# A change to a kernel

A Trainium2 kernel in raw Bass. Each change is traced through the code before it is run; then its result is given, and at the end why.

## The inputs

From the reference program:

~~~python
D_MODEL = 1024
BATCH = 1
SEQ = 512
DEPTH = 1
GRID_W = 64
CTX_LEN = 256
SSD_EXPAND = 2
D_INNER = SSD_EXPAND * D_MODEL
SSD_HEADDIM = 64
SSD_HEADS = D_INNER // SSD_HEADDIM
SSD_GROUPS = 4
SSD_STATE = 128
SSD_CONV = 5
SSD_CHUNK = 128
D_BC = SSD_GROUPS * SSD_STATE
D_XBC = D_INNER + 2 * D_BC
POOL_WINDOWS = (2, 4, 8, 16)
POOL_WIDTH = D_MODEL
POOL_GROUPS = len(POOL_WINDOWS)
POOL_GROUP_DIM = POOL_WIDTH // POOL_GROUPS
IN_SPLITS = (D_INNER, D_INNER + D_XBC, D_INNER + D_XBC + 2 * SSD_HEADS,
             D_INNER + D_XBC + 2 * SSD_HEADS + POOL_WIDTH)
IN_COLS = IN_SPLITS[-1] + 2 * D_MODEL
MOE_GROUPS = 4
MOE_EXPERTS_PER_GROUP = 8
MOE_EXPERTS = MOE_GROUPS * MOE_EXPERTS_PER_GROUP
MOE_TOP_K = 2
D_EXPERT = 512
MOE_BLOCK = 256
DEEPNORM_ALPHA = (2.0 * DEPTH) ** 0.25
DEEPNORM_BETA = (8.0 * DEPTH) ** -0.25
NORM_EPS = 1e-5
HEAD_DIM = 64
ATTN_HEADS = 8
ATTN_WIDTH = ATTN_HEADS * HEAD_DIM
ROPE_DIM = HEAD_DIM // 4
ROPE_THETA = 500000.0
HG_HEADS = 4
def setup_inputs(seed=0):
    out = dict(first_inputs(seed))
    for name, value in second_inputs(seed + 1).items():
        if name != "x":
            out[name + "_2"] = value
    return out
def setup_inputs(seed=0):
    import zlib
    import numpy as np
    out = dict(_drawn_inputs(seed))
    spreads = {}
    factors = {'ctx': 3.192,
     'conv_b': 4.468,
     'd_skip': 3.529,
     'b_router_group': 4.961,
     'b_router_expert': 6.749,
     'ffn1_norm_2': 5.463,
     'mix_norm_2': 3.493,
     'q_norm_2': 8.0,
     'k_norm_2': 8.0,
     'hg_out_norm_2': 7.486,
     'ffn2_norm_2': 7.761}
    for name, (base, spread) in spreads.items():
        noise = np.random.default_rng([zlib.crc32(name.encode()), seed]).standard_normal(out[name].shape)
        drawn = base * np.exp(spread * noise) if base else spread * noise
        out[name] = __import__('jax').numpy.asarray(drawn.astype(out[name].dtype))
    for name, factor in factors.items():
        out[name] = (out[name] * factor).astype(out[name].dtype)
    return out
~~~

## The kernel

This version passes the check below. Parts that the changes do not touch are left out, as marked.

~~~python
from contextlib import ExitStack
import numpy as np
import concourse.bass as bass
from concourse import mybir
F32 = mybir.dt.float32
FR = mybir.dt.float32r
I32 = mybir.dt.int32
U32 = mybir.dt.uint32
ALU = mybir.AluOpType
ACT = mybir.ActivationFunctionType
AX = mybir.AxisListType
ALPHA = 2.0 ** 0.25
# ... lines 13 to 43 left out
for _name in ("ident", "ones", "o1024", "o2048", "hb", "o128", "triU", "triL", "sU", "sL", "mF", "psw",
# ... lines 45 to 71 left out
    def next(self, key=None):
        self.n += self.step
        if key is not None:
            self.at[key] = self.n
        return self.sem, self.step
    def mark(self, key):
        self.at[key] = self.n
    def when(self, key):
        return self.sem, self.counted.get(key, 1)
# ... lines 81 to 85 left out
    def wait_ge(self, sem, value):
        if value > self.passed.get(sem.name, 0):
            self.e.wait_ge(sem, value)
            self.passed[sem.name] = value
class Banks:
    def __init__(self, banks, counted):
        self.banks, self.counted = banks, counted
        self.free = [(i, None, None) for i in range(len(banks))]
        self.of = {}
    def take(self, pe, key):
        i, signal, done = self.free.pop(0)
        if signal is not None:
            pe.wait_ge(*signal.when(done))
        self.of[key] = i
        return self.banks[i]
    def give(self, key, signal, done):
        self.free.append((self.of[key], signal, done))
# ... lines 103 to 123 left out
        self.slot, self.before, self.half, self.half_before = [], [], [], []
# ... lines 125 to 185 left out
    def __init__(self, nc, small, source, slots, at, halves, loads, hi_made, lo_made, pe_out, kept=False):
        self.nc, self.small, self.source, self.slots, self.halves = nc, small, source, slots, halves
        self.loads, self.w_hi, self.w_lo, self.pe_out = loads, hi_made, lo_made, pe_out
        self.at, self.before, had = at, [], {}
# ... lines 190 to 270 left out
        self.place, self.before, self.opened, self.numbers = {}, {}, {}, {}
# ... lines 272 to 311 left out
    def __init__(self, pe_out, dve_out, act_out, gathered, scattered, kept=None):
        self.kept = kept
        self.pe_out, self.dve_out, self.act_out = pe_out, dve_out, act_out
# ... lines 315 to 322 left out
        self.loads, self.w_hi, self.w_lo, self.pe_out = loads, w_hi, w_lo, pe_out
# ... lines 324 to 329 left out
    def take(self, pe, *key, kind="split"):
        n = self.n
        self.n += 1
        self.events.append(("take", key, kind))
        slot, half = (self.plan.slot[n], self.plan.half[n]) if self.plan.keys else (0, 0)
        shape = resolve(self.I, key).shape
        w = shape[1] * shape[2]
        if kind == "raw":
            pe.wait_ge(*self.loads[slot].when(n))
            return Tile(n, key, self.raw(slot, shape), None)
        pe.wait_ge(*(self.w_hi if kind == "whole" else self.w_lo).when(n))
        return Tile(n, key, *(self.halves[:, half, j, 0:w].rearrange("p (a b) -> p a b", a=shape[1]) for j in range(2)))
# ... lines 342 to 388 left out
        raw = self.quads.raw(*key[:2], BLOCK_OF[key[2]]) if kind == "quad" else self.slots[self.plan.slot[n]][:, 0:w]
        return self.halves[:, h, 0, 0:w], self.halves[:, h, 1, 0:w], raw
    def end(self, key, taken):
        if not self.plan.keys:
            return 0
        if key[0] == "back":
            return self.plan.backs[key[1]]
        return (self.plan.taken if taken else self.plan.done)[key]
    def upto(self, key):
        return self.plan.index[key] + 1 if self.plan.keys else 0
    def hi(self, act, *key, taken=False, itself=False):
        while self.hi_made < (self.upto(key) if itself else self.end(key, taken)):
            n = self.hi_made
            self.hi_made += 1
            if self.plan.keys[n][1] == "raw":
                continue
            hi, _lo, raw = self.views(n)
            if self.plan.keys[n][1] == "quad":
                self.quads.ready(act, *self.plan.keys[n][0])
            else:
                act.wait_ge(*self.loads[self.plan.slot[n]].when(n))
            if self.plan.half_before[n] is not None:
                act.wait_ge(*self.pe_out.when(("used", self.plan.half_before[n])))
            self.nc.scalar.activation(hi, raw, ACT.Copy).then_inc(*self.w_hi.next(n))
    def lo(self, dve, *key, taken=False, itself=False):
        while self.lo_made < (self.upto(key) if itself else self.end(key, taken)):
            n = self.lo_made
            self.lo_made += 1
            if self.plan.keys[n][1] not in ("split", "quad"):
                continue
            hi, lo, raw = self.views(n)
            dve.wait_ge(*self.w_hi.when(n))
            self.nc.vector.tensor_tensor(lo, raw, hi.bitcast(F32), ALU.subtract).then_inc(*self.w_lo.next(n))
def build(nc, I, outT, counted):
    first = counted is None
    counted = counted or {}
    made = {}
    ctx = ExitStack()
    with ctx:
        def sem(name):
            return ctx.enter_context(nc.semaphore(name))
        def signal(name, step=1):
            made[name] = Signal(sem(name), counted.get(name, {}), step)
            return made[name]
        psum = Banks([ctx.enter_context(nc.psum_tensor(f"bank{i}", [128, 512], F32)) for i in range(8)],
                     counted.get("banks", {}))
        pe, dve, act, pool, sp = (Engine(e) for e in (nc.tensor, nc.vector, nc.scalar, nc.gpsimd, nc.sync))
        pe_out, dve_out, act_out, pool_out = (signal(n) for n in ("pe_out", "dve_out", "act_out", "pool_out"))
        w_hi, w_lo = signal("w_hi"), signal("w_lo")
        w_load = [signal(f"w_load{i}", 16) for i in range(NRAW)]
        w_early = [signal(f"w_early{i}", 16) for i in range(NMORE)]
        x_load = [signal(f"x_load{i}", 16) for i in range(8 + NPAIR)]
# ... lines 441 to 446 stand in the diff
        spilled = [signal(f"spilled{i}", 16) for i in range(2)]
        z_in = [signal(f"z_in{i}", 16) for i in range(2)]
        yz_out = [signal(f"yz_out{i}", 16) for i in range(2)]
        fetched = [signal(f"fetched{i}", 16) for i in range(4)]
        h2_out, tables_in, scattered, result_out = (signal(n, 16) for n in ("h2_out", "tables_in", "scattered", "result_out"))
        counts_in = signal("counts_in", 16)
        yz_in = [signal(f"yz_in{i}", 16) for i in range(6)]
        gathered = [signal(f"gathered{i}", 16) for i in range(2)]
        y_in = [signal(f"y_in{i}", 16) for i in range(4)]
        arena = ctx.enter_context(nc.sbuf_tensor("arena", [128, WORDS], F32))
        base = nc.sbuf_base - 4 * WORDS
        at = [0]
        def place(name, shape, dt=F32, off=None):
            w = 1
            for x in shape[1:]:
                w *= x
            o_ = at[0] if off is None else off
            w = (w + 7) // 8 * 8
            if off is None:
                at[0] += w
            assert o_ + w <= WORDS, (name, o_ + w)
            return nc.alloc_sbuf_tensor_at(name, shape, dt, offset=base + 4 * o_)
        cur = [0]
        def here(name, shape, dt=F32):
            w = 1
            for x in shape[1:]:
                w *= x
            t_ = place(name, shape, dt, off=cur[0])
            cur[0] += (w + 7) // 8 * 8
            return t_
        def phase(start):
            cur[0] = start
        ZD = nc.dram_tensor("z_scratch", (16, 128, 512), F32, kind="Internal").ap()
        GD = nc.dram_tensor("g_scratch", (16, 128, 512), F32, kind="Internal").ap()
        UD = nc.dram_tensor("u_scratch", (4, 128, 4, 256), F32, kind="Internal").ap()
        YZD = nc.dram_tensor("yz_scratch", (16, 128, 512), F32, kind="Internal").ap()
        H2 = nc.dram_tensor("h2_scratch", (512, 1024), F32, kind="Internal").ap()
        YD = nc.dram_tensor("y_scratch", (1024, 1024), F32, kind="Internal").ap()
        H2_BY_HALF = H2.rearrange("(i p) (h n) -> p i h n", p=128, h=2)
        H2_HALVES, YD_HALVES = (t.rearrange("r (h n) -> (r h) n", h=2) for t in (H2, YD))
        raw = place("raw", [128, NRAW, 1024])
        HLB = place("HLB", [128, NHL, 2, 1024], FR)
        km = place("km", [128, NKM])
        pc = place("pc", [128, NPC])
        pr = place("pr", [128, NPR])
        HT_AT = at[0]
        HTh = place("HTh", [128, 8, 512], FR)
        HTl = place("HTl", [128, 8, 512], FR)
        mod = place("mod", [128, 48, 2])
        sm = place("sm", [128, 80])
        wk = place("wk", [128, 4, 2])
# ... lines 498 to 507 left out
        TMP = [place(f"tmp{i}", [128, 512]) for i in range(6)]
# ... lines 509 to 573 left out
        YLs = here("YLs", [128, SPARE, 512], FR)
        phase(AT + 8192)
        MGs = here("MGs", [128, 4, 2, 512], FR)
        phase(AT)
        MGt = here("MGt", [128, 4, 2, 512], FR)
        MG = [(MGs if k < 4 else MGt)[:, k % 4, :, :] for k in range(8)]
        phase(W1 + 2048)
        HR = here("HR", [128, 4, 1024])
        rt = here("rt", [128, 5500])
        LGT = here("LGT", [36, 512])
        assert cur[0] <= AT + 8192
        phase(W1)
        XGh, XGl = (here("XG" + p, [128, 8, 128], FR) for p in "hl")
        XG = [here(f"XG{i}", [128, 1024]) for i in range(2)]
        YO = [here(f"YO{i}", [128, 1024]) for i in range(2)]
        pairs = [here("pair2", [128, 2048])]
        EARLY_YI = cur[0]
        GT = here("GT", [128, 512])
        GTh, GTl = (here("GT" + p, [128, 4, 128], FR) for p in "hl")
        pairs.append(here("pair3", [128, 2048]))
        assert cur[0] <= AT + 8192
        phase(AT + 8192)
        pairs = [here(f"pair{i}", [128, 2048]) for i in range(2)] + pairs
        XGs = place("XGs", [128, 4, 128], off=W1)[:, :, :]
        GTs_last = XG[0][:, 0:256].rearrange("p (k n) -> p k n", k=2)
        GTs = place("GTs", [128, 2, 128], off=EARLY_YI + 512)[:, :, :]
        ht_pairs = [place(f"ht_pair{i}", [128, 2048], off=HT_AT + 2048 * i) for i in range(4)]
        tmp_pair = place("tmp_pair", [128, 2048], off=TMP_AT + 1024)
        dec_pair = place("dec_pair", [128, 2048], off=DEC)
        phase(W1)
        YI = here("YI", [128, 4, 2, 1024])
        assert cur[0] == EARLY_YI
        phase(W1)
        FA = here("FA", [128, 6, 2, 512], FR)
        FAh, FAl = FA[:, :, 0, :], FA[:, :, 1, :]
        TTh = here("TTh", [128, 3, 4, 256], FR)
        TTl = here("TTl", [128, 3, 4, 256], FR)
        quad_slots = [here(f"quad{i}", [128, 1024])[:, :] for i in range(4)]
        quad_slots += [place(f"quad{i}", [128, 1024], off=DEC + 1024 * (i - 4))[:, :] for i in (4, 5)]
        BS = place("BS", [128, 8, 512], off=W1 + 2048)
        phase(W1)
        HV = here("HV", [128, 4, 512])
        MX = here("MX", [128, 8, 512])
        RST = here("RST", [128, 512])
        AT2 = cur[0]
        QT = here("QT", [128, 4, 512])
        KT = here("KT", [128, 4, 512])
        VV = here("VV", [128, 4, 512])
        AL = here("AL", [128, 1280])
        CS = here("CS", [128, 2, 512])
        PT = [here(f"PT{i}", [128, 4, 128]) for i in range(2)]
# ... lines 625 to 630 stand in the diff
        assert cur[0] <= DEC_END
        phase(DEC)
        RC = here("RC", [128, 4, 512])
        assert cur[0] <= DEC_END
        phase(DEC)
        PICK = here("PICK", [128, 512], FR)
        YOh, YOl = (here("YO" + p, [128, 8, 128], FR) for p in "hl")
        assert cur[0] <= DEC_END
        phase(DEC)
        IDR = here("IDR", [128, 384], FR)
        SHIFT = [IDR[:, 128:384], IDR[:, 0:256]]
        ZZ = here("ZZ", [128, 8, 64])
        RR = here("RR", [128, 1024])
        MU_STD = here("MU_STD", [128, 512])
        assert cur[0] <= DEC_END
        QS = [EX, GG]
        QD, KD, KW, FF = TMP[2][:, :], TMP[3][:, :], TMP[4][:, :], TMP[5][:, :]
        KWT = RA[:, :].rearrange("p (t n) -> p t n", t=4)
        REC = SQ[:, :]
        SS = [CS[:, i // 4, (i % 4) * 128:(i % 4 + 1) * 128] for i in range(8)]
        phase(AT2)
        MXh = here("MXh", [128, 8, 512], FR)
        MXl = here("MXl", [128, 8, 512], FR)
        ro = [0]
        def rc(*shape):
            w = 1
            for x in shape:
                w *= x
            v = rt[:, ro[0]:ro[0] + w]
            ro[0] += w
            assert ro[0] <= 5500
            if len(shape) == 2:
                return v.rearrange("p (a b) -> p a b", a=shape[0])
            if len(shape) == 3:
                return v.rearrange("p (a b c) -> p a b c", a=shape[0], b=shape[1])
            return v
        lg, g8, gm, m32, lm, vm = rc(4, 36), rc(4, 8), rc(4, 8), rc(4, 32), rc(4, 32), rc(4, 8)
        OH, ohs, ga, ex, wt = rc(4, 2, 32), rc(4, 32), rc(4, 1), rc(4, 2), rc(4, 8)
        cnt, ove, send, sst, t32, eid, rk = rc(32), rc(32), rc(32), rc(32), rc(32), rc(NOV + 1), rc(4, 32)
        X, Y_, Q, R1, BL = rc(4, 2), rc(4, 2), rc(4, 2), rc(4, 2), rc(4, 2)
        PRD = rc(4, 2, 32)
        earlier = rc(5, 32)
        LE = rc(NOV, 32)
        SBA = rc(8, 128)
        SBB = rc(8, 2, NBLK)
        fl = rc(2, NBLK)
        em = rc(2, NBLK)
        SBW = rc(8, NBLK)
        GWB = rc(128)[0:36, :]
        bgv, slv, pbi, hi15, bgs, dia, tsl, esl = (rc(32) for _i in range(8))
        hn, scol, SL = rc(1), rc(1), rc(4, 2)
# ... lines 682 to 695 left out
        mm, transpose = nc.tensor.matmul, nc.tensor.transpose
# ... lines 697 to 699 left out
        def K(name, w=128, p=128):
            return km[0:p, KM[name]:KM[name] + w]
# ... lines 702 to 715 left out
        def prod(bank, parts, start=True, stop=True, ready=None):
# ... lines 717 to 724 left out
        def feature(bank, w, xh, xl, k0=0, n=8, **kw):
# ... lines 726 to 836 left out
        def pe_turn(key, srcs, signal, ready=None):
# ... lines 838 to 843 left out
            psum.give(key, signal, key)
# ... lines 845 to 1454 left out
            for c in range(3):
                ended(c, begun[c], products(c, begun[c], range(n - 2, n), start=False))
            for c in range(3, 8):
                w = ring.take(pe, w2, c, WIDE * chunk)
                psum.take(pe, (w2, chunk, c))
                ended(c, w, products(c, w, range(n)))
            pe_out.mark(("down", name, chunk))
        def pe_ffn(name, w1, w3, w2, q, between=None):
            if between:
                pe_ffn_first(name, w1, w3, between)
                pe_rms(name, dve_out)
            for f in range(2 if between else 0, 2 * PLAIN[q]):
                for w_ in (w1, w3):
                    w = ring.take(pe, w_, f)
                    bank = psum.take(pe, (w_, 0, f))
                    for ks in (range(4), range(4, 8)):
                        ins = prod(bank[:, :], [(w.hi[:, k, :], w.lo[:, k, :], HTh[:, k, :], HTl[:, k, :]) for k in ks],
                                   start=(ks[0] == 0), stop=(ks[-1] == 7),
                                   ready=[] if between else [dve_out.when((name, k)) for k in ks])
                    ins.then_inc(*pe_out.next((w_, 0, f)))
                    ring.done(w)
                psum.give((w1, 0, f), dve_out, ("t", name, f))
                psum.give((w3, 0, f), dve_out, ("g", name, f))
                if f == 0:
                    pe_rms(name)
            for chunk in range(4):
                for p in CHUNKS[chunk]:
                    if p >= PLAIN[q]:
                        pe_pair(name, q, p)
                pe_down(name, w2, chunk)
        def pe_qk():
            for n in range(10):
                if n < 8:
                    w = ring.take(pe, "w2in", n)
                    bank = psum.take(pe, ("qk", n))
                    feature(bank[:, :], w, HTh, HTl, ready=[dve_out.when(("nm", k)) for k in range(8)]).then_inc(
                        *pe_out.next(("qk", n)))
                    ring.done(w)
                    psum.give(("qk", n), dve_out, ("qs", n))
                if n == 0:
                    pe_rms("nm")
                if n == 1:
                    bank = psum.take(pe, "rtok")
                    pe.wait_ge(*act_out.when(("rs", "nm")))
                    for i in range(4):
                        ins = mm(bank[:, 2 * i:2 * i + 2], RN[:, cols(i)], K("ident", 2), start=True, stop=True)
                    ins.then_inc(*pe_out.next("rtok"))
                    psum.give("rtok", act_out, "rtok")
                if 0 <= n - 1 < 8:
                    m = n - 1
                    bank = psum.take(pe, ("qksum", m))
# ... lines 1506 to 1518 stand in the diff
                for c in range(2):
                    ws = [ring.take(pe, nm, c, a) for a in range(2)]
                    for i in range(4):
                        bank = psum.take(pe, (nm, c, i))
                        prod(bank[:, 0:256], [(HTh[:, k, cols(i)], HTl[:, k, cols(i)], ws[k // 4].hi[:, k % 4, :],
                                               ws[k // 4].lo[:, k % 4, :]) for k in range(8)]).then_inc(
                            *pe_out.next((nm, c, i)))
                        if i == 3:
                            ring.done(ws[0])
                            ring.done(ws[1])
                        psum.give((nm, c, i), act_out, (nm, c, i))
                        if i % 2:
                            yield
        BETWEEN = {2: 2, 7: 1, 8: 1}
        CYCLE = (4, 3, 4, 3, 4, 3, 3)
        def pe_projections():
            for h in range(4):
                for name, c in (("f", 12), ("q", 8), ("g", 16)):
                    w = ring.take(pe, "w2in", c + h)
                    bank = psum.take(pe, (name, h))
                    for k in range(8):
                        ins = prod(bank[:, :], [(w.hi[:, k, :], w.lo[:, k, :], HTh[:, k, :], HTl[:, k, :])],
                                   start=(k == 0), stop=(k == 7))
                        if k == 7:
                            ins.then_inc(*pe_out.next((name, h)))
                            ring.done(w)
                        yield
        EARLY_ROWS = (0, 1, 2, 4, 5, 6)
        EARLY_OUT = 3
        def pe_out_early():
            ws = []
            for c in range(EARLY_OUT):
                w = ring.take(pe, "wo2", c)
                ws.append(w)
                bank = psum.take(pe, ("wo2", c))
                for k in EARLY_ROWS:
                    pe.wait_ge(*act_out.when(("mxe", k)))
                    mm(bank[:, :], w.hi[:, k, :], HTh[:, k, :], start=(k == 0), stop=False)
                    mm(bank[:, :], w.lo[:, k, :], HTh[:, k, :], start=False, stop=False)
                    yield
            for k in EARLY_ROWS:
                for c in range(EARLY_OUT):
                    pe.wait_ge(*dve_out.when(("mxe", k)))
                    mm(psum[("wo2", c)][:, :], ws[c].hi[:, k, :], HTl[:, k, :], start=False, stop=False)
            for k in (3, 7):
                for c in range(EARLY_OUT):
                    ins = prod(psum[("wo2", c)][:, :], [(ws[c].hi[:, k, :], ws[c].lo[:, k, :], HTh[:, k, :], HTl[:, k, :])],
                               start=False, stop=(k == 7), ready=[dve_out.when(("mxe", k))])
                    if k == 7:
                        ins.then_inc(*pe_out.next(("wo2", c)))
                        ring.done(ws[c])
# ... lines 1570 to 1620 left out
        def pe_mix():
# ... lines 1622 to 1631 left out
            for n in range(34):
# ... lines 1633 to 1641 left out
                if 0 <= n - 1 < 32:
# ... lines 1643 to 1648 left out
                    for k in range(m % 4 + 1):
                        ins = transpose(bank[:, cols(k)], PB[m % 3][:, cols(k)], K("ident"))
# ... lines 1651 to 2189 left out
            activation(GATE[f % 2][:, :], GATE[f % 2][:, :], ACT.Silu).then_inc(*act_out.next(("silu", name, f)))
        def act_pair(name, w2, q, p, behind):
            first = p == CHUNKS[p // 3][0]
            act.wait_ge(*pe_out.when((q, p, "a11")))
            if behind:
                act.wait_ge(*dve_out.when(("u2", q, p - 1)))
            elif p >= 3:
                act.wait_ge(*dve_out.when((w2, p // 3 - 1, 7)))
            activation(SNAP[:, :], psum[(q, p, "x")][:, :], ACT.Copy).then_inc(*act_out.next(("s", q, p)))
            ring.hi(act, q, p, "a11")
            if behind:
                act_gated(name, 2 * p - 1)
            act.wait_ge(*pe_out.when((q, p, "s1")))
            if behind:
                act.wait_ge(*dve_out.when(("c22", q, p - 1)))
            activation(ZSNAP[:, :], psum[(q, p, "z")][:, :], ACT.Copy).then_inc(*act_out.next(("zs", q, p)))
            ring.hi(act, q, p, "s1")
            if behind:
                act_gated(name, 2 * p - 2)
            for op in ("a12", "s3", "s2", "a22"):
                ring.hi(act, q, p, op)
            act_silu(name, 2 * p + 1)
            ring.hi(act, q, p, "s4")
            act_silu(name, 2 * p)
        def act_ffn(name, w1, w3, w2, q, after):
            last = 2 * PLAIN[q] - 1
            for f in range(last + 1):
                if name == "n1" and f == 0:
                    act_rows(name, range(4))
                ring.hi(act, w1, f)
                if name == "n1" and f == 0:
                    act_rows(name, range(4, 8))
                ring.hi(act, w3, f)
                if f == 0:
                    act_rms(name, ("gr", 3) if name == "n2" else None)
                if f == last // 2:
                    for i in range(3):
                        act_sum(name, i)
                act_silu(name, f)
                act_gated(name, f)
            act.wait_ge(*pe_out.when((w3, 0, last)))
            act_sum(name, 3)
            for chunk, pairs in enumerate(CHUNKS):
                for p in pairs:
                    if p >= PLAIN[q]:
                        act_pair(name, w2, q, p, p - 1 in pairs and p > PLAIN[q])
                act_gated(name, 2 * pairs[-1] + 1)
                act_gated(name, 2 * pairs[-1])
                for c in range(8):
                    ring.hi(act, w2, c, WIDE * chunk)
                    if chunk == 3 and after and c:
# ... lines 2241 to 2246 stand in the diff
                    ring.hi(act, "w2in", n)
                    if n == 0:
                        act_rms("nm", ("f12", 3, 7))
                    if n == 1:
                        act.wait_ge(*pe_out.when("rtok"))
                        activation(rtok, psum["rtok"][:, 0:8], ACT.Copy).then_inc(*act_out.next("rtok"))
                    act.wait_ge(*dve_out.when(("qs", n)))
# ... lines 2254 to 2259 stand in the diff
                    if m:
                        act.wait_ge(*dve_out.when(("qkn", m - 1)))
                    act_rsqrt(("qk", m), RA[:, :], psum[("qksum", m)][:, :], "eps6")
                yield
        def act_vi():
            for nm, dst in (("w2v", VV), ("w2i", HV)):
                for c in range(2):
                    ring.hi(act, nm, c, 1, taken=True)
                    for i in range(4):
                        if i == 3:
                            ring.hi(act, nm, c, 1)
                        act.wait_ge(*pe_out.when((nm, c, i)))
                        act.wait_ge(*act_out.when("rtok"))
                        activation(dst[:, i, c * 256:(c + 1) * 256], psum[(nm, c, i)][:, 0:256], ACT.Copy,
                                   scale=rtok[:, 2 * i:2 * i + 1]).then_inc(*act_out.next((nm, c, i)))
                        if i % 2:
                            yield
        def act_recurrence(m):
            at_, i = divmod(m, 7)
            h = at_ - 1
            def silu():
                act.wait_ge(*dve_out.when(("gr", h)))
                activation(HGB, HGB, ACT.Silu).then_inc(*act_out.next(("hg", h)))
            if m == 28:
                act.wait_ge(*pe_out.when(("g", 3)))
                for k in EARLY_ROWS:
                    act.wait_ge(*dve_out.when(("o", 2 * k + 1) if k < 4 else ("mxr", k - 4)))
                    activation(HTh[:, k, :], MX[:, k, :], ACT.Copy).then_inc(*act_out.next(("mxe", k)))
            if i == 1 and h == 3:
                silu()
                act_logs()
            if i == 0 and h >= 0:
                act.wait_ge(*pe_out.when(("kwt", h)))
                activation(KWT, psum[("kwt", h)][:, :].rearrange("p (t n) -> p t n", t=4), ACT.Copy).then_inc(
                    *act_out.next(("kwt", h)))
            elif i == 2 and at_ < 4:
                ring.hi(act, "w2in", 12 + at_)
            elif i == 3:
                if h >= 0:
                    act.wait_ge(*pe_out.when(("rec", h)))
                    if h:
                        act.wait_ge(*dve_out.when(("mxr", h - 1)))
                    activation(REC, psum[("rec", h)][:, :], ACT.Square).then_inc(*act_out.next(("recsq", h)))
                if at_ < 4:
                    act.wait_ge(*dve_out.when(("fr", at_)))
                    activation(FF, FF, ACT.Sigmoid).then_inc(*act_out.next(("f", at_)))
                if 0 <= h < 3:
                    silu()
                if h < 3:
                    act_logs()
            elif i == 4:
# ... lines 2311 to 2327 left out
        def act_mix():
# ... lines 2329 to 2341 left out
            for n in range(34):
                if n < 32:
                    nk = (n % 4 + 1) * 128
                    act.wait_ge(*dve_out.when(("negm", n)))
                    activation(PB[n % 3][:, 0:nk], PB[n % 3][:, 0:nk], ACT.Exp, bias=MS[n % 3][:, 1:2],
# ... lines 2347 to 3234 left out
                    *dve_out.next(("t", name, f)))
                if f == last // 2:
                    for i in range(3):
                        dve_sum(name, i)
                dve.wait_ge(*pe_out.when((w3, 0, f)))
                dve.wait_ge(*act_out.when(("silu", name, f)))
                tensor_tensor(t[:, :], t[:, :], psum[(w3, 0, f)][:, :], ALU.mult).then_inc(*dve_out.next(("g", name, f)))
                dve_rest(name, f)
            dve_sum(name, 3)
            for chunk, pairs in enumerate(CHUNKS):
                for p in pairs:
                    if p >= PLAIN[q]:
                        dve_pair(name, q, p, p - 1 in pairs and p > PLAIN[q])
                dve_gates_odd(name, q, pairs[-1])
                dve_gates_even(name, q, pairs[-1])
                dve_rest(name, 2 * pairs[-1] + 1)
                dve_rest(name, 2 * pairs[-1])
                for c in range(8):
                    if chunk < 3 or c < 5:
                        ring.lo(dve, w2, c, WIDE * chunk)
                    y = TMP[c % 2]
                    dve.wait_ge(*pe_out.when((w2, chunk, c)))
                    if chunk < 3:
                        tensor_tensor(y[:, :], psum[(w2, chunk, c)][:, :], RN[:, :], ALU.mult).then_inc(
                            *dve_out.next(("r", w2, chunk, c)))
                        dve.wait_ge(*dve_out.when(("r", w2, chunk, c)))
                    scalar_tensor_tensor(out=XT[:, c, :], in0=y[:, :] if chunk < 3 else psum[(w2, chunk, c)][:, :],
                                         scalar=0.5, in1=XT[:, c, :], op0=ALU.mult, op1=ALU.add).then_inc(
                                             *dve_out.next((w2, chunk, c)))
                    if chunk == 3 and after and c > 1:
                        dve_scaled(after, c - 2)
            if after:
                dve_scaled(after, 6)
                dve_scaled(after, 7)
        def dve_qk():
            for n in range(10):
                if n < 8:
                    ring.lo(dve, "w2in", n)
                    dve.wait_ge(*act_out.when(("rs", "nm")))
                    dve.wait_ge(*pe_out.when(("qk", n)))
                    if n > 1:
                        dve.wait_ge(*dve_out.when(("qkn", n - 2)))
                    tensor_tensor(QS[n % 2], psum[("qk", n)][:, :], RN[:, :], ALU.mult).then_inc(
                        *dve_out.next(("qs", n)))
                if 0 <= n - 1 < 8:
                    m = n - 1
                    dve.wait_ge(*act_out.when(("rs", "qk", m)))
                    if m > 1:
                        dve.wait_ge(*pool_out.when(("qk", m - 2)))
                    scalar_tensor_tensor(out=TMP[2 + m % 2][:, :], in0=QS[m % 2],
                                         scalar=C("qn" if m < 4 else "kn", 0), in1=RA[:, :], op0=ALU.mult,
# ... lines 3286 to 3295 stand in the diff
            for nm in ("w2v", "w2i"):
                for c in range(2):
                    ring.lo(dve, nm, c, 1, taken=True)
                    for i in range(4):
                        if i == 3 and (nm, c) != ("w2i", 1):
                            ring.lo(dve, nm, c, 1)
                        if i % 2:
                            yield
        def dve_recurrence(m):
            at_, i = divmod(m, 7)
            h = at_ - 1
            if i == 0 and h >= 0:
                dve.wait_ge(*act_out.when(("kwe", h)))
                tensor_tensor(KW, KW, FF, ALU.mult).then_inc(*dve_out.next(("kw", h)))
                ring.lo(dve, "w2in", 8 + h)
                dve.wait_ge(*pe_out.when(("g", h)))
                if h:
                    dve.wait_ge(*dve_out.when(("mxr", h - 1)))
                tensor_tensor(HGB, psum[("g", h)][:, :], RN[:, :], ALU.mult).then_inc(*dve_out.next(("gr", h)))
            elif i == 1 and h >= 0:
                dve.wait_ge(*pe_out.when(("att", h)))
                nc.vector.copy_predicated(ATT.rearrange("p (c n) -> p c n", c=4),
                                          K("hgm").bitcast(U32).unsqueeze(1).to_broadcast([128, 4, 128]),
                                          psum[("att", h)][:, :].rearrange("p (c n) -> p c n", c=4)).then_inc(
                    *dve_out.next(("att", h)))
                dve.wait_ge(*pe_out.when(("add", h, 7)))
                for c in range(7):
                    dve.wait_ge(*dve_out.when(("carried", h, c)))
                    scalar_tensor_tensor(out=SS[c + 1], in0=SS[c], scalar=dc[:, c:c + 1],
                                         in1=psum[("add", h, c % 2)][:, cols(c // 2)], op0=ALU.mult,
                                         op1=ALU.add).then_inc(*dve_out.next(("carried", h, c + 1)))
            elif i == 2 and h >= 0:
                ring.lo(dve, "w2in", 16 + h)
            elif i == 3 and at_ < 4:
                dve.wait_ge(*pe_out.when(("f", at_)))
                if h >= 0:
                    dve.wait_ge(*dve_out.when(("kw", h)))
                tensor_tensor(FF, psum[("f", at_)][:, :], RN[:, :], ALU.mult).then_inc(*dve_out.next(("fr", at_)))
            elif i == 4:
                if at_ < 4:
                    dve.wait_ge(*act_out.when(("f", at_)))
                    tensor_scalar(FF, FF, lw[:, 16 + at_:17 + at_], lw[:, 12 + at_:13 + at_], ALU.mult, ALU.add).then_inc(
                        *dve_out.next(("ff", at_)))
                    ring.lo(dve, "w2in", 12 + at_)
            elif i == 5 and at_ < 4:
                dve.wait_ge(*act_out.when(("g", at_)))
                tensor_scalar(FF, FF, -1.0, 1.0, ALU.mult, ALU.add).then_inc(*dve_out.next(("k", at_)))
                nc.vector.tensor_tensor_scan(GG, RST[:, :], GG, 0.0, ALU.mult, ALU.add).then_inc(
                    *dve_out.next(("gsum", at_)))
            if h >= 0 and i == (5 if at_ < 4 else 4):
                dve.wait_ge(*act_out.when(("rs", "rec", h)))
# ... lines 3347 to 3366 left out
        def dve_mix():
# ... lines 3368 to 3397 left out
            for n in range(34):
                if n < 32:
# ... lines 3400 to 3404 left out
                    scalar_tensor_tensor(out=PB[i][:, 0:nk], in0=psum[("s", n)][:, 0:nk], scalar=0.125,
# ... lines 3406 to 3408 left out
                    nc.vector.tensor_reduce(MS[i][:, 0:1], PB[i][:, 0:nk], AX.X, ALU.max).then_inc(*dve_out.next())
# ... lines 3410 to 3412 left out
                if 0 <= n - 1 < 32:
# ... lines 3414 to 3419 left out
                    tensor_scalar(PB[i][:, 0:nk], PB[i][:, 0:nk], MS[i][:, 3:4], None, ALU.mult).then_inc(
# ... lines 3421 to 3603 left out
                    YD, bass.IndirectOffsetOnAxis(ap=ix[:, 1, 31:32], axis=0), YO[1][:, :], None,
                    bounds_check=1023, oob_is_err=False).then_inc(*S.scattered.next("zero"))
            if not S.kept:
                gather(0)
            gather(1)
            if S.kept:
                no_rows()
            for j in range(len(blocks)):
                if j + 2 < len(blocks):
                    if j + 2 == S.kept:
                        pool.wait_ge(*S.pe_out.when(("xg", j, 0 if tiles.small[j] else 1)))
                        nc.gpsimd.memset(XG[1][:, :], 0.0).then_inc(*pool_out.next("xg"))
                        pool.wait_ge(*pool_out.when("xg"))
                    gather(j + 2)
                if j:
                    scatter(j - 1)
            if not S.kept:
                scatter(len(blocks) - 1)
        def pool_combine():
            for t in range(2):
                a = SQUARES[t][0][:, :]
                for b in range(1, 3):
                    for n in range(b - 1 if b == 1 else b, b + 1):
                        pool.wait_ge(*act_out.when(("sq", 2, t, n)))
                    pool.wait_ge(*pool_out.now())
                    nc.gpsimd.tensor_tensor(a, a, SQUARES[t][b][:, :], ALU.add).then_inc(
                        *pool_out.next(("squares", t) if b == 2 else None))
        def pool_rms(name):
            for k in range(1, 8):
                pool.wait_ge(*act_out.when(("sq", name, k)))
                if k > 1:
                    pool.wait_ge(*pool_out.when(("sumsq", name, k - 1)))
                nc.gpsimd.tensor_tensor(SQ[:, :], TMP[2][:, :] if k == 1 else SQ[:, :], TMP[2 + k % 2][:, :],
                                        ALU.add).then_inc(*pool_out.next(("sumsq", name, k)))
        def pool_quads(name):
            source = I[name]
            def first(p):
                pool.wait_ge(*quads.loaded(name, p, "chain"))
                quads.add(source[p - PLAIN[name], 3], name, p, "s1")
            first(PLAIN[name])
            for p in range(PLAIN[name], 11):
                pool.wait_ge(*quads.split(name, p, "a11"))
                quads.add(source[p - PLAIN[name], 2], name, p, "s3")
                pool.wait_ge(*quads.split(name, p, "s1"))
                quads.add(source[p - PLAIN[name], 0], name, p, "s2")
                pool.wait_ge(*quads.split(name, p, "a12"))
                pool.wait_ge(*quads.summed(name, p, "s2"))
                quads.add(quads.raw(name, p, "chain"), name, p, "s4")
                if p < 10:
                    first(p + 1)
        def pool_mix():
# ... lines 3655 to 3660 stand in the diff
            for m in range(8):
                n = TMP[2 + m % 2][:, :]
                pool.wait_ge(*dve_out.when(("qkn", m)))
                pool.wait_ge(*tables_in.when("rst"))
                pool.wait_ge(*pool_out.now())
                nc.gpsimd.tensor_tensor(TMP[4][:, :], n, CS[:, 0, :], ALU.mult).then_inc(*pool_out.next(("rot", m)))
                pool.wait_ge(*pool_out.now())
                pool.wait_ge(*dve_out.when(("swap", m)))
                nc.gpsimd.tensor_tensor((QT if m < 4 else KT)[:, m % 4, :], TMP[4][:, :], n, ALU.add).then_inc(
                    *pool_out.next(("qk", m)))
        def gaps(filler, later):
            def gap(n, more=False, between=None):
                if more:
                    next(later, None)
                if between:
                    between()
                for _i in range(n):
                    next(filler, None)
                if more:
                    next(later, None)
            return gap
        nc.sync.dma_start(pc[:, :], I["pc"]).then_inc(*params_in.next("pc"))
        act_start()
        ring.lend()
        pe_start()
        dve_start()
        fillers = pe_fill(), act_fill(), dve_fill()
        laters = pe_modulation_later(), act_modulation_later(), dve_modulation_later()
        gatings = [scan(gaps(filler, later)) for scan, filler, later in
                   zip((pe_scan, act_scan, dve_scan), fillers, laters)]
        gatings.append(pool_scan())
        for filler in fillers + laters:
            for _f in filler:
                pass
        found = {}
        def weights(j, name, a):
            if j < 2:
                w = I[name][j]
            else:
                if j not in found:
                    sp.wait_ge(*dve_out.when("eids"))
                    found[j] = nc.sync.value_load(eids[0:1, j:j + 1], min_val=0, max_val=31)
                w = I[name][bass.ds(found[j], 1)].rearrange("e p k n -> p (e k) n")
            return w[:, 2 * a:2 * a + 2, :] if name == "ed" else w[:, 4 * a:4 * a + 4, :]
        others_at = [2, 3, 10, 6, 8, 7, 9, 11]
        raw_pairs = [raw[:, 2 * i:2 * i + 2, :].rearrange("p a b -> p (a b)") for i in range(2)]
        tiles = ExpertTiles(nc, [j > 1 and j % 2 == 0 for j in range(32)], weights,
                            raw_pairs + [p[:, :] for p in pairs + ht_pairs + [tmp_pair, dec_pair]],
                            [0, 1, *others_at, *15 * [0, 1, 4, 5, *others_at], 2, 3],
                            HLB, x_load, x_hi, x_lo, pe_out, kept=True)
        pe_branches(gatings[0])
# ... lines 3712 to 3754 left out
        with nc.If(nov > 0):
            o_pe, o_dve, o_act, o_hi, o_lo = (signal("o_" + n) for n in ("pe", "dve", "act", "hi", "lo"))
            o_load = [signal(f"o_load{i}", 16) for i in range(2)]
            S = Signals(o_pe, o_dve, o_act, [signal(f"o_gathered{i}", 16) for i in range(2)], signal("o_scattered", 16))
# ... lines 3759 to 3769 left out
            held = [psum.of[("yo", 31, n)] for n in range(2)]
# ... lines 3771 to 3833 left out
        table.update(tiles=ring.events, banks=psum.of, o_banks=psum2.of)
# ... lines 3835 to 3855 left out
def _constants():
# ... lines 3857 to 3875 left out
    put("psw", ((md < 8) & (m == n + 8)) | ((md >= 8) & (md < 16) & (m == n - 8)))
# ... lines 3877 to 3964 left out
~~~

## The check

Each version is built for the chip and then run in the instruction-level simulator with its race detector on. The run must end, and the outputs must be finite and agree with the reference within bounds. A version can fail by a data race, a semaphore race, a deadlock, NaN or inf, wrong values, a read of memory that it has not written, or a refusal by the build. The simulator fills memory that was never written with NaN and refuses most reads of bytes that still belong to an earlier tile.

## Change 1, to the kernel above

~~~diff
--- before.py
+++ after.py
@@ -441,6 +441,7 @@
         x_hi, x_lo = signal("x_hi"), signal("x_lo")
         params_in, consts_in, x_again, ctx_in = (signal(n, 16) for n in ("params_in", "consts_in", "x_again", "ctx_in"))
         sel_in = signal("sel_in", 16)
+        swap_in = [signal(f"swap_in{i}", 16) for i in range(2)]
         q_load = [signal(f"q_load{i}", 16) for i in range(6)]
         q_sum = [signal(f"q_sum{i}", 16) for i in range(6)]
         x_in = [signal(f"x_in{i}", 16) for i in range(2)]
@@ -625,6 +626,7 @@
         MS = [here(f"ms{i}", [128, 8]) for i in range(3)]
         PB = [TMP[0], TMP[1], here("PB2", [128, 512])]
         AL_AT = [0, 128, 384, 768]
+        SWAPPED = [TMP[5], PB[2]]
         phase(DEC)
         GG, EX, ATT, HGB = (here("hg" + n_, [128, 512])[:, :] for n_ in "abcd")
         RN = here("RN", [128, 512])
@@ -1506,13 +1508,6 @@
                     pe.wait_ge(*act_out.when(("qksq", m)))
                     mm(bank[:, :], K("hb"), TMP[m % 2][:, :], start=True, stop=True).then_inc(*pe_out.next(("qksum", m)))
                     psum.give(("qksum", m), act_out, ("ln", "qk", m))
-                if 0 <= n - 2 < 8:
-                    m = n - 2
-                    bank = psum.take(pe, ("swap", m))
-                    pe.wait_ge(*dve_out.when(("qkn", m)))
-                    mm(bank[:, :], K("psw"), TMP[2 + m % 2][:, :], start=True, stop=True).then_inc(
-                        *pe_out.next(("swap", m)))
-                    psum.give(("swap", m), dve_out, ("swap", m))
                 yield
         def pe_vi():
             for nm in ("w2v", "w2i"):
@@ -2241,6 +2236,15 @@
                         act_scaled(after, c - 1, (w2, chunk, c - 1))
             if after:
                 act_scaled(after, 7, (w2, 3, 7))
+        def act_swap(m):
+            act.wait_ge(*dve_out.when(("qkn", m)))
+            if m > 1:
+                act.wait_ge(*dve_out.when(("swap", m - 2)))
+            else:
+                act.wait_ge(*pool_out.when("swap0"))
+            for to, of in ((0, 8), (8, 0), (64, 72), (72, 64)):
+                ins = nc.scalar.dma_start(SWAPPED[m % 2][to:to + 8, :], TMP[2 + m % 2][of:of + 8, :])
+                ins.then_inc(*swap_in[m % 2].next(m))
         def act_qk():
             for n in range(10):
                 if n < 8:
@@ -2254,6 +2258,8 @@
                     if n > 1:
                         act.wait_ge(*pe_out.when(("qksum", n - 2)))
                     activation(TMP[n % 2][:, :], QS[n % 2], ACT.Square).then_inc(*act_out.next(("qksq", n)))
+                if 0 <= n - 2 < 8:
+                    act_swap(n - 2)
                 if 0 <= n - 1 < 8:
                     m = n - 1
                     act.wait_ge(*pe_out.when(("qksum", m)))
@@ -3286,10 +3292,10 @@
                                          op1=ALU.mult).then_inc(*dve_out.next(("qkn", m)))
                 if 0 <= n - 2 < 8:
                     m = n - 2
-                    dve.wait_ge(*pe_out.when(("swap", m)))
+                    dve.wait_ge(*swap_in[m % 2].when(m))
                     dve.wait_ge(*pool_out.when(("rot", m)))
                     dve.wait_ge(*tables_in.when("rst"))
-                    tensor_tensor(TMP[2 + m % 2][:, :], psum[("swap", m)][:, :], CS[:, 1, :], ALU.mult).then_inc(
+                    tensor_tensor(TMP[2 + m % 2][:, :], SWAPPED[m % 2][:, :], CS[:, 1, :], ALU.mult).then_inc(
                         *dve_out.next(("swap", m)))
                 yield
         def dve_vi():
@@ -3655,6 +3661,8 @@
             pool.wait_ge(*pe_out.when("mix"))
             pool.wait_ge(*dve_out.when(("nm", 7)))
             pool.wait_ge(*act_out.when(("nm", 7)))
+            for t in SWAPPED:
+                nc.gpsimd.memset(t[:, :], 0.0).then_inc(*pool_out.next("swap0"))
             nc.gpsimd.dma_start(CS[:, :, :], I["cs"]).then_inc(*tables_in.next("cs"))
             nc.gpsimd.dma_start(AL[:, :], I["al"]).then_inc(*tables_in.next("al"))
             nc.gpsimd.dma_start(RST[:, :], I["rst"]).then_inc(*tables_in.next("rst"))
~~~

### Trace

1. The diff, hunk by hunk.
- Hunk 1: two new signals `swap_in0`, `swap_in1`, step 16.
- Hunk 2: `SWAPPED = [TMP[5], PB[2]]`, aliases of existing [128, 512] fp32 tiles.
- Hunk 3: `pe_qk` loses the `psw` matmul, the take and give of bank `("swap", m)`, the wait on `("qkn", m)` and the `pe_out` increment.
- Hunk 4: `act_swap(m)`: waits, then four SBUF-to-SBUF DMAs of 8 partitions on ACT's queue, incrementing `swap_in[m % 2]`.
- Hunk 5: `act_swap(n - 2)` is called in `act_qk`.
- Hunk 6: DVE waits on `swap_in` and reads `SWAPPED[m % 2]` in place of PSUM.
- Hunk 7: `pool_mix` memsets both tiles under key `"swap0"`.

2. Counts on `swap_in`. `next(key)` does `self.n += self.step` and `self.at[key] = self.n`, so the last of four calls sets the key. On `swap_in0`: m=0 gives 64, m=2 128, m=4 192, m=6 256; `swap_in1` the same for m=1, 3, 5, 7. DVE waits for all four DMAs of trip m.
Can increments of trip m+2 fill that count? The Trainium skill, "DMA: Bandwidth & Descriptors", warns that DMAs in flight on one semaphore can satisfy a wait early. Trip m+2 is issued only after `act.wait_ge(*dve_out.when(("swap", m - 2)))`, and that DVE instruction follows its wait on the trip's full count. One group of four is in flight per semaphore, and only its total is waited for. Closed.

3. Values. `psw` holds ones where `(md < 8) & (m == n + 8)` or `md` in 8..15 and `m == n - 8`. The definition of `md` is left out. With HEAD_DIM 64 and ROPE_DIM 16, the pairs are rows 0..7 with 8..15 and 64..71 with 72..79. The copies `(0, 8), (8, 0), (64, 72), (72, 64)` do that swap, 8 rows each. The swap is symmetric, so the transpose in the matmul does not matter. Other rows came out as zero from the matmul; now the memset supplies zeros and the DMAs never touch them. The values agree provided nothing else writes the two tiles.

4. Legality. The DMAs take partitions from dim 0, rows of 2 KiB, same dtype, no cast: fit for HWDGE on ACT. The four destinations are disjoint. The new `tensor_tensor` has two SBUF inputs, `SWAPPED[..][:, :]` and `CS[:, 1, :]`, both starting at partition 0, so they share a quadrant. The memset is GpSimd on SBUF. No memory is added, only two semaphores.

5. Source of the DMA, `TMP[2 + m % 2]`. The writer is DVE `("qkn", m)`, which `act_swap` waits for. GpSimd `("rot", m)` reads it at the same time, read against read. The overwrite by DVE `("swap", m)` follows `swap_in[m % 2].when(m)`, so the DMA reads are done. The next write `("qkn", m + 2)` waits on `pool_out ("qk", m)`, which waits on `("swap", m)`. All three orders stand on printed waits.

6. Destination. m=0 and m=1 wait on `pool_out.when("swap0")`; the key is overwritten by the second memset, so the value is the count after both. For m=2..7 the wait on `("swap", m - 2)` covers DVE's read of the same tile. DVE's read of the zero rows is ordered through memset, ACT wait, DMA, DVE wait.

7. The memsets against earlier users. They follow `pool.wait_ge` on `pe_out "mix"`, `dve_out ("nm", 7)` and `act_out ("nm", 7)`. `PB2` is placed in the same phase as `CS`, `AL` and `RST`, whose loads sit behind the same three waits. The last pre-mix user of `TMP[5]` is left out. GpSimd's write to neighbouring `TMP[4]` comes later, after `("qkn", 0)`, so it proves nothing here. The two `("nm", 7)` keys are produced after `(w2, 3, 7)`, the end of the preceding FFN on DVE; the semaphores count in sequence, so waiting for them covers the earlier signalled ACT and DVE work. `pool_rms` touches `SQ`, `TMP[2]`, `TMP[3]` only.

8. Later users. `FF = TMP[5]` is first written by DVE `("fr", 0)` in `dve_recurrence`, and `PB[2]` by DVE at n=2 of `dve_mix`'s loop. Do they land inside the qk stage or race the read `("swap", 6)` of `TMP[5]` and `("swap", 7)` of `PB[2]`? `QD, KD, KW` alias `TMP[2..4]` and `PB[0], PB[1]` alias `TMP[0], TMP[1]`, which the qk stage uses throughout, and scores need `QT` and `KT` from `("qk", m)`, which follows `("swap", m)`. A score loop after the qk stage therefore reaches `PB[2]` through PE's bank `("s", n)`. For `FF`, `("fr", 0)` waits on `pe_out ("f", 0)` only; its place relative to `dve_qk` is in the left-out body of `dve_mix`. The printed lines show no `FF` write inside the qk trips.

9. Deadlock. ACT trip n: square `("qksq", n)`, `act_swap(n - 2)`, then rsqrt of m = n-1. `act_swap(n - 2)` needs `("qkn", n - 2)`, made in DVE trip n-1 from ACT's rsqrt of trip n-1, and `("swap", n - 4)`, DVE trip n-2. Both are behind. n=2: waits `("qkn", 0)` and `"swap0"`; the memsets need only the three earlier waits. DVE trip 2: `("qs", 2)`, `("qkn", 1)` needing rsqrt 1, which ACT issues after `act_swap(0)`, then `swap_in0 >= 64`. ACT's swap needs nothing from that part of DVE trip 2. n=5: `act_swap(3)` waits `("qkn", 3)` and `("swap", 1)`, DVE trips 4 and 3. n=9: `act_swap(7)` waits `("qkn", 7)`, DVE trip 8, and `("swap", 5)`. No cycle forms.

10. Waits lost with the PE block. PE's wait on `("qkn", m)` is gone, as is the later wait on `dve_out ("swap", m)` when the bank was retaken. PE in this stage reads `HTh`, `HTl`, `RN` and `TMP[m % 2]`, each behind its own wait, and writes banks through `take`, which waits on the recorded `give`. The rotation changes, but `psum.of` is recounted. Banks `("qk", n)` are freed by `("qs", n)`, `("qksum", m)` by `("ln", "qk", m)`; fewer banks are held. DVE loses its wait on `pe_out ("swap", m)`, which implied `("qksum", m + 1)` done; DVE still gets that through `("rs", "qk", m + 1)`. Score matmuls' waits on `("qk", m)` are untouched.

11. Weighing. Counts, operand rules and wait cycles all close on printed lines. The riskiest new access is the DMA write into `SWAPPED[m % 2]` against the memset and DVE's earlier read, closed by `pool_out.when("swap0")` and `dve_out.when(("swap", m - 2))`. The remaining doubt is the reuse of `TMP[5]` as `FF`, where ordering lines are left out; a fault there would be a data race. The version is expected to pass.

Verdict before the run: it passes the check (chance of passing: 77 in 100).

### Result

The version passed the check. It also gave the right result on a Trainium2 chip.

## Why change 1 passed

A near version was refused by the build:

~~~text
AssertionError: Cannot rearrange SBTensorHandle or PSumTensorHandle across different partitions
  line 2338, in act_mix: next(turns[0])
  line 2262, in act_qk: act_swap(n - 2)
  line 2245, in act_swap: a, b = (t[:, :].rearrange("(a p) n -> a p n", a=2) for t in (TMP[2 + m % 2], SWAPPED[m % 2]))
  line 2245, in <genexpr>: a, b = (t[:, :].rearrange("(a p) n -> a p n", a=2) for t in (TMP[2 + m % 2], SWAPPED[m % 2]))
~~~

From that version to this one:

~~~diff
--- before.py
+++ after.py
@@ -2243,7 +2243,7 @@
             else:
                 act.wait_ge(*pool_out.when("swap0"))
-            a, b = (t[:, :].rearrange("(a p) n -> a p n", a=2) for t in (TMP[2 + m % 2], SWAPPED[m % 2]))
-            nc.scalar.dma_start(b[:, 0:8, :], a[:, 8:16, :]).then_inc(*swap_in[m % 2].next())
-            nc.scalar.dma_start(b[:, 8:16, :], a[:, 0:8, :]).then_inc(*swap_in[m % 2].next(m))
+            for to, of in ((0, 8), (8, 0), (64, 72), (72, 64)):
+                ins = nc.scalar.dma_start(SWAPPED[m % 2][to:to + 8, :], TMP[2 + m % 2][of:of + 8, :])
+                ins.then_inc(*swap_in[m % 2].next(m))
         def act_qk():
             for n in range(10):
~~~

The weakest place is the shape of the DMA operands in `act_swap`. The swap moves partitions 0..7 with 8..15 and 64..71 with 72..79. The passing loop `for to, of in ((0, 8), (8, 0), (64, 72), (72, 64))` gives each block its own DMA, sliced as `[to:to + 8, :]`, so partitions come from dim 0 alone.

The near version used two DMAs over `rearrange("(a p) n -> a p n", a=2)`, which splits the 128 partitions of an SBUF tile into 2 × 64 and leaves `p`, a partition step, in the second dim. The rule comes from the message, raised at that line: "Cannot rearrange SBTensorHandle or PSumTensorHandle across different partitions". No program was built. The Trainium skill, "DMA: Bandwidth & Descriptors", gives the matching chip rule: an SBUF-side pattern whose later dim steps whole partitions runs but addresses bytes inside one partition's row, and separate DMAs are the way round. That mis-addressing is not run here, since the builder stopped first.

With four DMAs, `next(m)` is called four times and `self.at[key] = self.n` keeps the last count, so `swap_in[m % 2].when(m)` waits for 64, 128, 192, 256: all four copies. The wait on `("swap", m - 2)` keeps the next group from filling that count early.

The trace in hindsight. Steps 4 and 2 decided it: partitions from dim 0, and full counts 64 to 256. Step 8's "`QD, KD, KW` alias `TMP[2..4]` ... which the qk stage uses throughout" holds. 

Step 3 rested on the left-out `md`; step 7 on left-out users of `TMP[5]` and the bytes under `PB2`; step 8 on the left-out body of `dve_mix`; step 10 on the unseen release of QT and KT to the score matmuls. Correct values settle step 3's swap pairs. The race detector's pass settles steps 7, 8 and 10 for the simulated run; the chip's right result shows no harm on that run but proves no ordering.

To carry over. When a partition permutation moves from a matmul to SBUF-to-SBUF DMAs, check that each operand reaches its partitions by slicing dim 0, not by a rearrange that splits the partition dim, and that the reader waits for the full count of all DMAs in the group.
